# Rework of the QKV-to-attention hand-over in layer A: Q/K staging buffers, early cache loads, sample-query buffer, ring order, and the order of the first sample and prompt scores

A Trainium2 kernel in raw Bass, reviewed for correctness before it was run.

## The reference

~~~python
import math
import jax, jax.numpy as jnp
from jax import lax
import numpy as np
D_MODEL = 1024
BATCH = 1
SEQ = 512
DEPTH = 2
DEC_BATCH = 8
DEC_SEQ = 16
PAST_LEN = 1024
CHUNK = 64
Q_BLOCK = 128
N_A_LAYERS = max(1, DEPTH // 2)
N_B_LAYERS = DEPTH - N_A_LAYERS
DH_A = 64
H_A = D_MODEL // (2 * DH_A)
DV_A = 2 * DH_A
H_B = 16
DH_B = D_MODEL // H_B
D_FF = ((8 * D_MODEL + 3 * 256 - 1) // (3 * 256)) * 256
ROPE_THETA = 10000.0
EPS = 1e-6
kernel_name = 'yoco_diffattn_stickbreaking_stream_step'
def rms_norm(x, g):
    xf = x.astype(jnp.float32)
    y = xf * lax.rsqrt(jnp.mean(xf * xf, axis=-1, keepdims=True) + EPS)
    return (y * g.astype(jnp.float32)).astype(x.dtype)
def rope(x, pos):
    half = DH_A // 2
    inv = ROPE_THETA ** (-jnp.arange(half, dtype=jnp.float32) / half)
    ang = pos.astype(jnp.float32)[:, None] * inv[None, :]
    cos = jnp.cos(ang)[None, :, None, None, :]
    sin = jnp.sin(ang)[None, :, None, None, :]
    xf = x.astype(jnp.float32)
    x1, x2 = xf[..., :half], xf[..., half:]
    out = jnp.concatenate([x1 * cos - x2 * sin, x2 * cos + x1 * sin], axis=-1)
    return out.astype(x.dtype)
def diff_attention(q, k, v, lam, q_pos0):
    Tq, Tk = q.shape[1], k.shape[1]
    scale = DH_A ** -0.5
    outs = []
    for start in range(0, Tq, Q_BLOCK):
        stop = min(start + Q_BLOCK, Tq)
        last = q_pos0 + stop - 1
        k_end = min(Tk, (last // CHUNK + 1) * CHUNK)
        qb, kb, vb = q[:, start:stop], k[:, :k_end], v[:, :k_end]
        s = jnp.einsum('bqhcd,bkhcd->bhcqk', qb, kb).astype(jnp.float32) * scale
        q_chunk = (q_pos0 + jnp.arange(start, stop)) // CHUNK
        k_chunk = jnp.arange(k_end) // CHUNK
        mask = k_chunk[None, :] <= q_chunk[:, None]
        p = jax.nn.softmax(jnp.where(mask, s, -jnp.inf), axis=-1)
        w = p[:, :, 0] - lam * p[:, :, 1]
        outs.append(jnp.einsum('bhqk,bkhd->bqhd', w.astype(v.dtype), vb))
    return jnp.concatenate(outs, axis=1)
def stick_breaking_attention(q, k, v, q_pos0):
    Tq, Tk = q.shape[1], k.shape[1]
    scale = DH_B ** -0.5
    outs = []
    for start in range(0, Tq, Q_BLOCK):
        stop = min(start + Q_BLOCK, Tq)
        k_end = max(1, min(Tk, q_pos0 + stop - 1))
        qb, kb, vb = q[:, start:stop], k[:, :k_end], v[:, :k_end]
        z = jnp.einsum('bqhd,bkhd->bhqk', qb, kb).astype(jnp.float32) * scale
        q_pos = q_pos0 + jnp.arange(start, stop)
        mask = jnp.arange(k_end)[None, :] < q_pos[:, None]
        log_1m = jnp.where(mask, jax.nn.log_sigmoid(-z), 0.0)
        suffix = lax.cumsum(log_1m, axis=3, reverse=True) - log_1m
        a = jnp.where(mask, jnp.exp(jax.nn.log_sigmoid(z) + suffix), 0.0)
        outs.append(jnp.einsum('bhqk,bkhd->bqhd', a.astype(v.dtype), vb))
    return jnp.concatenate(outs, axis=1)
def swiglu(h, w_gate_up, w_down):
    gu = h @ w_gate_up
    g, u = gu[..., :D_FF], gu[..., D_FF:]
    return (jax.nn.silu(g) * u) @ w_down
def diff_attn_layer(h, past_k, past_v, pos0, w_qkv, g_q, g_k, lam_p, g_sub, w_o, lam_init):
    B, T, _ = h.shape
    nqk = H_A * 2 * DH_A
    qkv = h @ w_qkv
    q = qkv[..., :nqk].reshape(B, T, H_A, 2, DH_A)
    k = qkv[..., nqk:2 * nqk].reshape(B, T, H_A, 2, DH_A)
    v = qkv[..., 2 * nqk:].reshape(B, T, H_A, DV_A)
    pos = pos0 + jnp.arange(T, dtype=jnp.int32)
    q = rope(rms_norm(q, g_q), pos)
    k = rope(rms_norm(k, g_k), pos)
    k_all = k if past_k is None else jnp.concatenate([past_k, k], axis=1)
    v_all = v if past_v is None else jnp.concatenate([past_v, v], axis=1)
    lp = lam_p.astype(jnp.float32)
    lam = jnp.exp(jnp.sum(lp[0] * lp[1])) - jnp.exp(jnp.sum(lp[2] * lp[3])) + lam_init
    o = diff_attention(q, k_all, v_all, lam, pos0)
    o = rms_norm(o, g_sub) * (1.0 - lam_init)
    return o.reshape(B, T, H_A * DV_A) @ w_o, k, v
def shared_kv(x, kv_norm_g, w_kv_s):
    B, T, _ = x.shape
    kv = rms_norm(x, kv_norm_g) @ w_kv_s
    k = kv[..., :H_B * DH_B].reshape(B, T, H_B, DH_B)
    v = kv[..., H_B * DH_B:].reshape(B, T, H_B, DH_B)
    return k, v
def stick_breaking_layer(h, k_all, v_all, pos0, w_q, w_o):
    B, T, _ = h.shape
    q = (h @ w_q).reshape(B, T, H_B, DH_B)
    o = stick_breaking_attention(q, k_all, v_all, pos0)
    return o.reshape(B, T, H_B * DH_B) @ w_o
def trunk(x, past_k_a, past_v_a, past_k_s, past_v_s, pos0,
          norm_mix_g, norm_ffn_g, w_qkv_a, q_norm_g_a, k_norm_g_a, lambda_a, subln_g_a, w_o_a,
          kv_norm_g, w_kv_s, w_q_b, w_o_b, w_gate_up, w_down):
    new_k_a, new_v_a = [], []
    k_s_new = v_s_new = k_s_all = v_s_all = None
    for i in range(DEPTH):
        h = rms_norm(x, norm_mix_g[i])
        if i < N_A_LAYERS:
            pk = None if past_k_a is None else past_k_a[i]
            pv = None if past_v_a is None else past_v_a[i]
            lam_init = 0.8 - 0.6 * math.exp(-0.3 * i)
            mix, nk, nv = diff_attn_layer(h, pk, pv, pos0, w_qkv_a[i], q_norm_g_a[i], k_norm_g_a[i],
                                          lambda_a[i], subln_g_a[i], w_o_a[i], lam_init)
            new_k_a.append(nk)
            new_v_a.append(nv)
        else:
            if i == N_A_LAYERS:
                k_s_new, v_s_new = shared_kv(x, kv_norm_g, w_kv_s)
                if past_k_s is None:
                    k_s_all, v_s_all = k_s_new, v_s_new
                else:
                    k_s_all = jnp.concatenate([past_k_s, k_s_new], axis=1)
                    v_s_all = jnp.concatenate([past_v_s, v_s_new], axis=1)
            j = i - N_A_LAYERS
            mix = stick_breaking_layer(h, k_s_all, v_s_all, pos0, w_q_b[j], w_o_b[j])
        x = x + mix
        x = x + swiglu(rms_norm(x, norm_ffn_g[i]), w_gate_up[i], w_down[i])
    return x, jnp.stack(new_k_a), jnp.stack(new_v_a), k_s_new, v_s_new
def setup_inputs(seed: int = 0) -> dict:
    key = jax.random.key(seed)
    ks = jax.random.split(key, 20)
    def nrm(k, shape, scale=1.0):
        return jax.random.normal(k, shape, jnp.float32) * scale
    qkv_cols = 2 * H_A * 2 * DH_A + H_A * DV_A
    return {
        'x_prompt': nrm(ks[0], (BATCH, SEQ, D_MODEL)),
        'x_sample': nrm(ks[1], (DEC_BATCH, DEC_SEQ, D_MODEL)),
        'cache_k_a': nrm(ks[2], (N_A_LAYERS, DEC_BATCH, PAST_LEN, H_A, 2, DH_A)),
        'cache_v_a': nrm(ks[3], (N_A_LAYERS, DEC_BATCH, PAST_LEN, H_A, DV_A)),
        'cache_k_s': nrm(ks[4], (DEC_BATCH, PAST_LEN, H_B, DH_B)),
        'cache_v_s': nrm(ks[5], (DEC_BATCH, PAST_LEN, H_B, DH_B)),
        'norm_mix_g': 1.0 + nrm(ks[6], (DEPTH, D_MODEL), 0.02),
        'norm_ffn_g': 1.0 + nrm(ks[7], (DEPTH, D_MODEL), 0.02),
        'w_qkv_a': nrm(ks[8], (N_A_LAYERS, D_MODEL, qkv_cols), D_MODEL ** -0.5),
        'q_norm_g_a': 1.0 + nrm(ks[9], (N_A_LAYERS, DH_A), 0.02),
        'k_norm_g_a': 1.0 + nrm(ks[10], (N_A_LAYERS, DH_A), 0.02),
        'lambda_a': nrm(ks[11], (N_A_LAYERS, 4, DH_A), 0.1),
        'subln_g_a': 1.0 + nrm(ks[12], (N_A_LAYERS, DV_A), 0.02),
        'w_o_a': nrm(ks[13], (N_A_LAYERS, H_A * DV_A, D_MODEL), (H_A * DV_A) ** -0.5),
        'kv_norm_g': 1.0 + nrm(ks[14], (D_MODEL,), 0.02),
        'w_kv_s': nrm(ks[15], (D_MODEL, 2 * H_B * DH_B), D_MODEL ** -0.5),
        'w_q_b': nrm(ks[16], (N_B_LAYERS, D_MODEL, H_B * DH_B), D_MODEL ** -0.5),
        'w_o_b': nrm(ks[17], (N_B_LAYERS, H_B * DH_B, D_MODEL), (H_B * DH_B) ** -0.5),
        'w_gate_up': nrm(ks[18], (DEPTH, D_MODEL, 2 * D_FF), D_MODEL ** -0.5),
        'w_down': nrm(ks[19], (DEPTH, D_FF, D_MODEL), D_FF ** -0.5),
    }
def reference(x_prompt, x_sample, cache_k_a, cache_v_a, cache_k_s, cache_v_s,
              norm_mix_g, norm_ffn_g, w_qkv_a, q_norm_g_a, k_norm_g_a, lambda_a, subln_g_a, w_o_a,
              kv_norm_g, w_kv_s, w_q_b, w_o_b, w_gate_up, w_down):
    weights = (norm_mix_g, norm_ffn_g, w_qkv_a, q_norm_g_a, k_norm_g_a, lambda_a, subln_g_a, w_o_a,
               kv_norm_g, w_kv_s, w_q_b, w_o_b, w_gate_up, w_down)
    y_prompt, k_a_prompt, v_a_prompt, k_s_prompt, v_s_prompt = trunk(
        x_prompt, None, None, None, None, 0, *weights)
    past_len = cache_k_s.shape[1]
    y_sample, k_a_sample, v_a_sample, k_s_sample, v_s_sample = trunk(
        x_sample, cache_k_a, cache_v_a, cache_k_s, cache_v_s, past_len, *weights)
    return (y_prompt, y_sample, k_a_prompt, v_a_prompt, k_s_prompt, v_s_prompt,
            k_a_sample, v_a_sample, k_s_sample, v_s_sample)
_drawn_inputs = setup_inputs
def setup_inputs(seed=0):
    import zlib
    import numpy as np
    out = dict(_drawn_inputs(seed))
    spreads = {}
    factors = {'norm_ffn_g': 3.348,
     'q_norm_g_a': 3.154,
     'subln_g_a': 4.008,
     'kv_norm_g': 8.28,
     'cache_k_s': 4.686}
    for name, (base, spread) in spreads.items():
        noise = np.random.default_rng([zlib.crc32(name.encode()), seed]).standard_normal(out[name].shape)
        drawn = base * np.exp(spread * noise) if base else spread * noise
        out[name] = __import__('jax').numpy.asarray(drawn.astype(out[name].dtype))
    for name, factor in factors.items():
        out[name] = (out[name] * factor).astype(out[name].dtype)
    return out
~~~

## The kernel before

This version passed the check below.

Parts that the change does not touch are left out, as marked.

~~~python
from contextlib import ExitStack
import numpy as np
import concourse.bass as bass
from concourse import mybir
F32 = mybir.dt.float32
F32R = mybir.dt.float32r
BF16 = mybir.dt.bfloat16
ALU = mybir.AluOpType
ACT = mybir.ActivationFunctionType
AX = mybir.AxisListType
P = 128
D = 1024
KT = D // P
SEQ, DEC_B, DEC_T, PAST = 512, 8, 16, 1024
TOK = SEQ + DEC_B * DEC_T
TT = TOK // P
HALF = TOK // 2
DH = 64
D_FF = ((8 * D + 3 * 256 - 1) // (3 * 256)) * 256
UC = 256
QB = SEQ // P
G = 2
KEYS = PAST + DEC_T
N_PAIRS = DEC_B * G
EPS = 1e-6
LAM_INIT = 0.2
SCALE = DH ** -0.5
NEG = -2.0 ** 100
CHUNKS = [8, 8, 6]
assert sum(CHUNKS) * P == D_FF
H = P // 2
M_QA, M_Q0, M_Q1, M_KA, M_KB, M_S, M_N = np.cumsum([0, P, P, P, H, H, DEC_T]).tolist()
C_ID, C_SEL, C_A, C_B, C_B0, C_COS, C_SIN, C_N = np.cumsum([0, P, 64, 1, 1, DEC_B, TT * 32, TT * 32]).tolist()
S_G, S_SUB, S_QK, S_LAM, S_N = np.cumsum([0, 5 * KT, 1, 2 * DH, 4 * DH]).tolist()
G_MIX0, G_FFN0, G_KV, G_MIX1, G_FFN1 = range(5)
class Chain:
    def __init__(self, eng, sem):
        self.eng, self.sem, self.n = eng, sem, 0
    def link(self, ins):
        ins.then_inc(self.sem, 1)
        self.n += 1
        self.eng.wait_ge(self.sem, self.n)
def program(nc, a_x, a_w, a_ka, a_va, a_ks, a_vs, a_masks, a_const, a_small, o_y, o_ka, o_va, o_ks, o_vs):
    with ExitStack() as ctx:
        def sem(name):
            return ctx.enter_context(nc.semaphore(name))
        def sb(stack, name, shape, dt=F32):
            return stack.enter_context(nc.sbuf_tensor(name, shape, dt))
# ... lines 49 to 77 left out
            sb(s, "pad_h2", [P, 4096])
            h2_hi = sb(s, "h2_hi", [P, KT, TOK], F32R)
            sb(s, "pad_o", [P, 4 * KT * UC + 2 * KT * TOK + KT * SEQ + 256])
            o_hi = sb(s, "o_hi", [P, KT, TOK], F32R)
            o_lo = sb(s, "o_lo", [P, KT, TOK], F32R)
        with ExitStack() as s:
            sb(s, "pad_w", [P, 4096 + KT * TOK])
            kv = [[sb(s, f"kv{i}{h}", [P, KT * UC]) for i in (1, 2)] for h in range(2)]
            pp0 = sb(s, "pp0", [P, 2, SEQ])
            qs = sb(s, "qs", [P, 2, KT, 2 * DEC_T])
            pw0 = sb(s, "pw0", [P, 2, SEQ + 4])
            sel = sb(s, "sel", [P, 64])
            sp_b = sb(s, "sp_b", [P, PAST + P])
            sw = sb(s, "sw", [P, KEYS + 8])
            pp1 = sb(s, "pp1", [P, 2, SEQ])
            pw1 = sb(s, "pw1", [P, 2, SEQ + 4])
            wt = sb(s, "wt", [P, 2, 2 * QB, P])
            sp1 = sb(s, "sp1", [P, PAST + P])
            sb(s, "pad_a", [P, 152])
# ... lines 97 to 144 left out
        ps = ctx.enter_context(nc.psum_tensor("ps", [P, 8, 512], F32))
# ... lines 146 to 167 left out
        UNITS = u0
# ... lines 169 to 272 left out
        class PairNorm(Norm):
# ... lines 274 to 337 left out
            def add(self, pool, t):
                pool.wait_ge(mix["sq"], self.i * KT + t + 1)
                if t == 1:
                    nc.gpsimd.tensor_tensor(total, sq2[:, 0, :], sq2[:, 1, :], ALU.add).then_inc(mix["sum"], 1)
                elif t > 1:
                    pool.wait_ge(mix["sum"], self.i * (KT - 1) + t - 1)
                    nc.gpsimd.tensor_tensor(total, total, sq2[:, t % 2, :], ALU.add).then_inc(mix["sum"], 1)
        def wide(x):
            return x[:, :, :].rearrange("p k c -> p (k c)").rearrange("p (k c) -> p k c", k=KT // 2)
# ... lines 347 to 351 left out
        def first_unit(pe, h_ready):
            for i in range(KT // 2):
                pe.wait_ge(*((piece["lo"], i + 1) if i < 3 else (lo_done, 1)))
                pe.wait_ge(h_ready[0], i + 1)
                for t in range(TT):
                    last = token_product(t, 0, i)
                    if i == KT // 2 - 1:
                        last.then_inc(mm, 1)
        def token_unit(pe, ph, j, ev, free=None, k_done=None, between=None):
            pe.wait_ge(lo_done, split_count(ph, j))
            for t in range(TT):
                if j % 2 == 0 and j > 0:
                    pe.wait_ge(ev, (j // 2 - 1) * TT + t + 1)
                elif j == 0 and free is not None:
                    free(t)
                for i in range(KT // 2):
                    last = token_product(t, j % 2, i)
                    if k_done is not None and t == TT - 1 and i < KT // 2 - 1:
                        last.then_inc(k_done, 1)
                last.then_inc(mm, 1)
                if between is not None:
                    between(t)
        def token_evac(act, ph, m, dst, ev, before=None):
            for t in range(TT):
                if before is not None:
                    before(t)
                act.wait_ge(mm, tiles_before(ph, 2 * m + 1) + (t + 1))
                nc.scalar.activation(dst(t), ps[:, t, :], ACT.Copy, scale=rstd_col[:, t:t + 1]).then_inc(ev, 1)
        def quarter(n):
            return work[:, 2 * n:2 * n + 2, :].rearrange("p a n -> p (a n)")\
                .rearrange("p (t c) -> p t c", t=TT)
        stage = work[:, 0:4, :].rearrange("p a n -> p (a n)").rearrange("p (t c) -> p t c", t=TT)
        rot, swp = quarter(2), quarter(3)
        NH = TT * UC // DH
        sumsq, rstd = st[:, 8:8 + NH], st[:, 32:32 + NH]
        def half_stage(j):
            return stage[:, :, j % 2 * UC:(j % 2 + 1) * UC]
        def qk_transposes(pe, j):
            pe.wait_ge(qk["rot"], j + 1)
            if j > 0:
                pe.wait_ge(qk["tev"], j)
            for n in range(2):
                for t in range(TT):
                    out = ps[:, 5 + n, t * P:(t + 1) * P] if t < QB else ps[:, 7, n * P:(n + 1) * P]
                    last = nc.tensor.transpose(out, rot[:, t, n * P:(n + 1) * P], ident)
            last.then_inc(qk["tr"], 1)
        def qk_square(act, j):
            act.wait_ge(qk["ev"], (j // 2 + 1) * TT)
            if j > 0:
                act.wait_ge(qk["rot"], j)
            nc.scalar.activation(swp, half_stage(j), ACT.Square).then_inc(qk["sq"], 1)
        def qk_root(act, j):
            act.wait_ge(qk["ms"], j + 1)
            nc.scalar.activation(rstd, sumsq, ACT.Ln, bias=eps, scale=1.0 / DH).then_inc(qk["ln"], 1)
            act.wait_ge(qk["ln"], j + 1)
            nc.scalar.activation(rstd, rstd, ACT.Exp, scale=-0.5).then_inc(qk["rstd"], 1)
        def qk_tevac(act, j):
            act.wait_ge(qk["tr"], j + 1)
            nc.scalar.activation(qkp[:, bass.ds(j * 2, 2), :], ps[:, 5:7, :], ACT.Copy)
            nc.scalar.activation(qks[:, bass.ds(j * 2, 2), :],
                                 ps[:, 7, 0:2 * P].rearrange("p (n c) -> p n c", n=2), ACT.Copy)\
                .then_inc(qk["tev"], 1)
        def qk_dve(dve, ch, j):
            which, part = j // 4, half_stage(j)
            dve.wait_ge(qk["sq"], j + 1)
            nc.vector.tensor_reduce(sumsq, swp.rearrange("p t (h d) -> p t h d", d=DH), AX.X, ALU.add)\
                .then_inc(qk["ms"], 1)
# ... lines 419 to 422 left out
            if j > 0:
                dve.wait_ge(qk["tr"], j)
            if j > 4:
                dve.wait_ge(qk["stored"], (j - 4) * 16)
            h4 = UC // DH
            def v(x, lo, hi):
# ... lines 429 to 433 left out
            ch.link(nc.vector.tensor_tensor(v(swp, 32, DH), v(part, 0, 32), tab(rope_s, 32, DH), ALU.mult))
            nc.vector.tensor_tensor(rot, rot, swp, ALU.add).then_inc(qk["rot"], 1)
        def slot(m, k):
            return (k + KT - 2) % KT if m is o_lo else k
# ... lines 438 to 552 left out
        N_F = sum(CHUNKS)
# ... lines 554 to 869 left out
                    residual_dve(dve, d, lambda e: split_lo(e, d, 4, 0), hook, ch, f == 1)
        def flat(x):
            return x[:, :, :].rearrange("p k c -> p (k c)")
        work_flat = flat(work)
        x_flat = flat(xT)
        ring = {"x0": x_flat[:, 0:2048], "x1": x_flat[:, 2048:4096],
                "work0": work_flat[:, 0:2048], "work1": work_flat[:, 2048:4096],
                "extra": extra[:, :], "raw1": w_raw[:, 1, :, :].rearrange("p k c -> p (k c)"),
                "w_hi0": kv[0][0][:, :], "w_lo0": kv[1][0][:, :], "w_hi1": kv[0][1][:, :], "w_lo1": kv[1][1][:, :]}
        RING_A = ("x0 x1 extra work0 work1 raw1 w_hi0 w_lo0", "x0 x1 w_hi1 w_lo1 extra work0 work1 raw1 w_hi0 w_lo0")
        RING_B = ("x0 x1 extra raw1 w_hi0 w_lo0", "x0 x1 work0 work1 w_hi1 w_lo1 extra raw1 w_hi0 w_lo0")
        PLACES = RING_A[1].split()
        cache_order = [("k", 0)]
        for n in range(N_PAIRS):
            cache_order += [("k", n + 1), ("v", n)] if n + 1 < N_PAIRS else [("v", n)]
        cache_order = [(kind, n, h) for kind, n in cache_order for h in range(2)]
        swt = [swt0[:, :].rearrange("p (k c) -> p k c", k=KT),
               work_flat[:, 4096:5120].rearrange("p (k c) -> p k c", k=KT)]
        STEPS = KT * QB
        B_N, B_O, B_SUB, B_PT, B_PS, B_PV = 2, 3, 3, (4, 3), 5, 7
        OT_C, WN_C = 2 * P, 3 * P
        landing = sems("ring", "r0 r1 r2 r3 r4 r5 r6 r7 r8 r9 nz")
        class Attention:
            def __init__(self, layer, ka, va):
# ... lines 894 to 899 left out
                              (" pu pz u p pd" if self.b else " pm nm rl sq sh sl ms ln rstd y"))
                self.s.update(landing)
                self.cleared = G if self.b else 0
                self.pp = (pp0, pp1 if self.b else pp1_a)
                self.pw = (pw0, pw1 if self.b else pw1_a)
                self.sp = (sp_b if self.b else sp_a, sp1)
                self.p = self.s["p" if self.b else "x"]
                self.maps = 2 if self.b else 1
                self.pt_banks = 2 if self.b else 1
                self.place = dict(zip(cache_order, names))
                self.before = {o: [x for x in cache_order[:i] if self.place[x] == self.place[o]]
                               for i, o in enumerate(cache_order)}
            @staticmethod
            def bank(n):
                return B_PS if n == 0 else 0
            def z(self, n):
                b = self.bank(n)
                return ps[:, b:b + 3, :].rearrange("p b c -> p (b c)")[:, 0:KEYS]
            def piece(self, kind, n, h):
                name = self.place[kind, n, h]
                earlier = list(ta.place.values()).count(name) if self.b else 0
                return ring[name], (self.s[f"r{PLACES.index(name)}"],
                                    16 * (earlier + len(self.before[kind, n, h]) + 1))
            def last_used(self, name):
                kind, n, h = [x for x in cache_order if self.place[x] == name][-1]
                return self.s[kind + "used"], 2 * n + h + 1
# ... lines 926 to 929 left out
            def wait(eng, which, value):
                if value > 0:
                    eng.wait_ge(which, value)
            def loads(self, sp_, part, free):
                s = self.s
                for o in cache_order[part]:
# ... lines 936 to 961 left out
                return [(k, r) for k in (2 * n - 1, 2 * n) if k >= 0 for r in range(2) if len(self.blocks(k, r))]
            def blocks(self, k, r):
                n = k % QB + 1
                return [(c, j) for c in range(self.maps) for j in range(n)][4 * r:4 * r + 4]
            def pe_ps(self, k):
                pe, s = nc.tensor, self.s
                t, i = divmod(k, QB)
                n = (i + 1) * P
                self.wait(pe, s["pz" if self.b else "px"], k)
                if k == 1:
                    pe.wait_ge(s["x"], 1)
                for c in range(2):
                    d = slice(c * DH, (c + 1) * DH)
                    nc.tensor.matmul(ps[:, B_PS + c, 0:n], qkp[d, t, i * P:(i + 1) * P], qkp[d, KT + t, 0:n],
                                     start=True, stop=False, skip_group_check=True)
                for h, q, m in ((0, M_Q0, M_KB), (1, M_Q1, M_KB)) if self.b else ((1, M_QA, M_KA),):
                    keys = slice(n - P + h * H, n - P + (h + 1) * H)
                    for c in range(2):
                        d = slice(c * DH, (c + 1) * DH)
# ... lines 981 to 983 left out
            def pe_pt(self, k, r):
# ... lines 985 to 987 left out
                if k == 0 and not self.b:
                    pe.wait_ge(qk["ev"], 6 * TT)
                self.copied(pe, self.rounds(k) + r + 1 - self.pt_banks)
                if self.pt_bank(k, r) == B_O:
# ... lines 992 to 1005 left out
                    for c in range(self.maps):
                        last = nc.tensor.matmul(ps[c * m:(c + 1) * m, B_PV, q],
                                                v5[:, j, t * P + c * m:t * P + (c + 1) * m],
                                                wt[:, k % 2, c * (i + 1) + j, :], start=j == 0, stop=j == i,
                                                skip_group_check=True)
                last.then_inc(s["pv"], 1)
            def pe_s(self, n, part=range(2)):
                pe, s = nc.tensor, self.s
                b, g = divmod(n, G)
                q = qs[:, b % 2]
                if 0 in part:
                    pe.wait_ge(s["q"], self.queries(n))
                    self.wait(pe, s["x"], n)
                if n == 0:
                    pe.wait_ge(s["pz" if self.b else "px"], 1)
                for h in part:
                    self.wait(pe, s[("wev", "wne")[h]], n)
                    kh, landed = self.piece("k", n, h)
                    kh = kh.rearrange("p (t c) -> p t c", t=4)
                    pe.wait_ge(*landed)
                    for t in range(4):
                        last = nc.tensor.matmul(ps[self.rows(t), self.bank(n) + h, :], q[:, 4 * g + t, :], kh[:, t, :],
                                                start=True, stop=True, skip_group_check=True)
                    last.then_inc(s["kused"], 1)
# ... lines 1030 to 1042 left out
            def pe_w1(self, n):
                pe, s, g = nc.tensor, self.s, n % G
                pe.wait_ge(self.p, n + 1)
                if n == 0:
                    pe.wait_ge(*((kq["qev"], KT - 1) if self.b else (qk["ev"], 6 * TT - 2)))
                for k in range(4):
                    last = nc.tensor.transpose(ps[:, 0, k * P:(k + 1) * P], self.sp[g][:, k * P:(k + 1) * P], ident)
# ... lines 1050 to 1294 left out
            def act_b(self, act, first, stored):
# ... lines 1296 to 1336 left out
                for t in range(6, KT):
                    self.act_hi(t)
            def dve_pm(self, ch, k):
                s, p, n = self.s, k % 2, (k % QB + 1) * P
                nc.vector.wait_ge(s["ps"], k + 1)
                self.wait(nc.vector, s["px"], k - 1)
                nc.vector.tensor_reduce(st[:, 8 + 2 * p:10 + 2 * p], ps[:, B_PS:B_PS + 2, 0:n], AX.X, ALU.min)\
                    .then_inc(s["pm"], 1)
            def dve_comb(self, ch, k):
                s, p, n = self.s, k % 2, (k % QB + 1) * P
                nc.vector.wait_ge(s["px"], k + 1)
                self.wait(nc.vector, s["pt"], k - 1)
                l, r = st[:, 12 + 2 * p:14 + 2 * p], st[:, 56 + 2 * p:58 + 2 * p]
# ... lines 1350 to 1352 left out
                nc.vector.scalar_tensor_tensor(w, self.pp[p][:, 0, 0:n], r[:, 0:1], w, ALU.mult, ALU.add)\
                    .then_inc(s["pw"], 1)
            def dve_prod(self, ch, k, between=None):
                s, p, n = self.s, k % 2, (k % QB + 1) * P
                nc.vector.wait_ge(s["pu"], k + 1)
# ... lines 1358 to 1361 left out
                if between is not None:
                    between()
                nc.vector.wait_ge(s["pz"], k + 1)
                x = self.pp[p][:, :, 0:n]
                nc.vector.tensor_tensor(x, x, self.pw[p][:, :, SEQ - n + 1:SEQ + 1], ALU.mult).then_inc(s["pw"], 1)
            def queries(self, n):
                return n // G + (2 if self.b and n > 0 else 1)
            def dve_q(self, b, tiles=slice(0, KT)):
                s = self.s
                self.wait(nc.vector, s["s"], 2 * b - 2)
                new = slice(b * DEC_T, (b + 1) * DEC_T)
                for c in range(2):
                    rows_ = slice(c * DH, (c + 1) * DH)
                    last = nc.vector.tensor_scalar(qs[rows_, b % 2, tiles, c * DEC_T:(c + 1) * DEC_T],
                                                   qks[rows_, tiles, new], 1.0, None, ALU.mult)
                last.then_inc(s["q"], 1)
            def dve_sm(self, n):
                s, g = self.s, n % G
                nc.vector.wait_ge(s["s"], n + 1)
                nc.vector.tensor_reduce(st[:, 16 + g:17 + g], self.z(n), AX.X, ALU.min).then_inc(s["nm"], 1)
            def dve_rl(self, n):
                s, g = self.s, n % G
                nc.vector.wait_ge(s["x"], n + 1)
# ... lines 1385 to 1422 left out
                for t in ((slice(0, 2), slice(2, 4)), (slice(4, 8),))[g]:
                    x = slot(o_lo, t.start)
                    last = nc.vector.tensor_tensor(o_lo[:, x:x + t.stop - t.start, SEQ:TOK], qks[:, t, :],
                                                   o_hi[:, t, SEQ:TOK].bitcast(F32), ALU.subtract)
                last.then_inc(self.s["los"], 1)
            def prompt_ready(self, k):
                return self.s["lo"], k + 1
            def sample_ready(self, k):
                return self.s["los"], 1 if k < KT // 2 else 2
            def dve_a(self, dve, ch, begin, ended, first, stored):
                s = self.s
                for w in begin:
                    dve.wait_ge(*w)
                ch.link(nc.vector.memset(qs[:, :, :, :], 0.0))
                self.dve_q(0)
                self.dve_pm(ch, 0)
                self.dve_comb(ch, 0)
                self.dve_sm(0)
                dve.wait_ge(*ended)
                nc.vector.tensor_scalar(sel[:, :], const[:, C_SEL:C_SEL + 64], coef, None, ALU.mult)
                for n in range(N_PAIRS):
                    k = 2 * n
                    self.dve_pm(ch, k + 1)
                    self.dve_w2(n)
                    self.dve_wn(n)
                    if n > 0:
                        self.dve_o(n - 1)
# ... lines 1450 to 1463 left out
                    if n % 2 == 1 and n > 1:
                        self.sub_y((n - 3) // 2)
                dve.wait_ge(*self.last_used("w_lo0"))
                split_lo(dve, first, 0, 0)
                dve.wait_ge(s["pvs"], N_PAIRS)
# ... lines 1469 to 1478 left out
                self.dve_lo(5)
                self.dve_lo(6)
                self.dve_los(0)
                self.dve_lo(7)
                self.sub_y(9)
                self.dve_los(1)
            def dve_b_begin(self, dve, ch):
                nc.vector.memset(pw0[:, :, SEQ:SEQ + 4], 1.0)
                nc.vector.memset(sw[:, KEYS:KEYS + 4], 1.0)
                ch.link(nc.vector.memset(qs[:, :, :, :], 0.0))
                dve.wait_ge(kq["qev"], KT // 2)
                self.dve_q(0, slice(0, KT // 2))
                self.dve_prod(ch, 0)
            def dve_new(self, n):
                self.dve_wn(n)
                if n > 0:
                    self.dve_o(n - 1)
            def dve_b(self, dve, ch, first, stored):
                dve.wait_ge(kq["qev"], KT)
                nc.vector.memset(pw1[:, :, SEQ:SEQ + 4], 1.0)
                self.dve_q(0, slice(KT // 2, KT))
                for n in range(N_PAIRS):
# ... lines 1501 to 1508 left out
                    if n + 1 < N_PAIRS:
                        self.dve_sprod(ch, n + 1)
                dve.wait_ge(*self.last_used("w_lo0"))
                split_lo(dve, first, 0, 0)
                dve.wait_ge(self.s["pvs"], N_PAIRS)
# ... lines 1514 to 1591 left out
        def kq_dve(dve, ph, ev, tile0, scale, last, ahead=None, rooted=None, between=None):
            row = rstd_row.rearrange("p (a c) -> p a c", a=1)
            for j in range(4):
# ... lines 1595 to 1600 left out
                for n in range(2):
                    if j == 3 and n == 1 and between is not None:
                        between()
                    dve.wait_ge(mm, tiles_before(ph, j) + (n + 1))
                    t, b = tile0 + 2 * j + n, 2 * n
                    nc.vector.scalar_tensor_tensor(qkp[:, t:t + 1, 0:HALF], ps[:, b:b + 1, 0:HALF], scale,
# ... lines 1607 to 1609 left out
                    nc.vector.scalar_tensor_tensor(qks[:, t:t + 1, :], ps[:, b + 1:b + 2, SEQ - HALF:HALF], scale,
                                                   row[:, :, SEQ:TOK], ALU.mult, ALU.mult).then_inc(ev, 1)
        norms = {"mix0": Norm(G_MIX0, 0, col_n=0), "ffn0": PairNorm(G_FFN0, 0, 0, 0),
                 "kv": Norm(G_KV, 1, row_n=1, col_n=1), "ffn1": PairNorm(G_FFN1, 1, 2, KT * 4)}
# ... lines 1614 to 1617 left out
        def _(sp_):
# ... lines 1619 to 1626 left out
            def load_units(u0, u1):
                with sp_.Fori(0, (u1 - u0) // 2) as i:
                    for k in range(2):
                        load(i * 2 + (u0 + k), k)
            def load_x(tiles, name):
                sp_.dma_start(xT[:, tiles, :], a_x[:, tiles, :]).then_inc(loaded[name], 16)
            for i in range(4):
                sp_.dma_start(w_raw[:, 0, 2 * i:2 * i + 2, :].rearrange("p k c -> p (k c)"),
# ... lines 1635 to 1637 left out
                if i == 0:
                    sp_.dma_start(small[:, :], a_small).then_inc(loaded["small"], 16)
            load_x(slice(4, 6), "x2")
            load_x(slice(6, 8), "x3")
            load(1, 1)
            sp_.dma_start(const[:, :], a_const).then_inc(loaded["const"], 16)
            sp_.dma_start(v5[:, 0, 0:M_N], a_masks).then_inc(loaded["masks"], 16)
            u_a, u_b = units["oa"][0], units["ob"][0]
            load_units(2, 4)
            ta.loads(sp_, slice(0, 3), {r: [(norm["lo"], KT), (norm["sq"], KT)] for r in ("x0", "x1")})
            load_units(4, u_a)
            ta.loads(sp_, slice(3, 5), {"work0": [(qk["stored"], 64), (qk["tr"], 8)]})
            load(u_a, 0)
            ta.loads(sp_, slice(5, None), {"raw1": [(lo_done, splits[u_a - 1])],
                                           "w_hi0": [(mm, tiles_before("qkv", 11))],
                                           "w_hi1": [(mm, tiles_before("oa", 0))]})
            sp_.wait_ge(*ta.last_used("raw1"))
            load(u_a + 1, 1)
            sp_.wait_ge(*ta.last_used("x1"))
            for i in range(4):
                sp_.dma_start(xT[:, 2 * i:2 * i + 2, :], a_x[:, 2 * i:2 * i + 2, :]).then_inc(loaded[f"x{i}"], 16)
            u_v = units["vs"][0]
            for u in range(u_a + 2, u_v):
                load(u, u % 2)
            sp_.wait_ge(x_done, KT * 4)
            sp_.dma_start(o_y, xT[:, :, :]).then_inc(kept, 16)
            for u in range(u_v, u_b + 1):
                load(u, u % 2)
            tb.loads(sp_, slice(0, None), {"x0": [(kept, 16), (mix1["lo"], KT)], "raw1": [(lo_done, splits[u_b - 1])],
                                           "w_hi0": [(mm, tiles_before("qb", 3))],
                                           "work0": [(mm, tiles_before("ob", 0))]})
            sp_.wait_ge(*tb.last_used("raw1"))
            load(u_b + 1, 1)
            sp_.wait_ge(*tb.last_used("x1"))
            for i in range(4):
                sp_.dma_start(xT[:, 2 * i:2 * i + 2, :], o_y[:, 2 * i:2 * i + 2, :]).then_inc(loaded[f"x{i}"], 16)
            for u in range(u_b + 2, UNITS):
                load(u, u % 2)
            for i in range(3):
                sp_.wait_ge(x_done, KT * 7 + 2 * i + 2)
                sp_.dma_start(o_y[:, 2 * i:2 * i + 2, :], xT[:, 2 * i:2 * i + 2, :]).then_inc(stored, 16)
            sp_.wait_ge(x_done, KT * 8 - 1)
            sp_.dma_start(o_y[:, KT - 2, :], xT[:, KT - 2, :]).then_inc(stored, 16)
            for h in range(2):
                sp_.wait_ge(x_done, KT * 8 + h)
                tokens = slice(h * HALF, (h + 1) * HALF)
                sp_.dma_start(o_y[:, KT - 1, tokens], xT[:, KT - 1, tokens]).then_inc(stored, 16)
            sp_.wait_ge(stored, 96)
        @block.gpsimd
        def _(pool):
            for j in range(4, 8):
                pool.wait_ge(qk["rot"], j + 1)
                settle(pool)
                nc.gpsimd.dma_start(o_ka[:, (j - 4) * UC:(j - 3) * UC].rearrange("(t p) c -> p t c", p=P), rot)\
                    .then_inc(qk["stored"], 16)
            for j in range(4):
                if j == 2:
                    ta.pad(pool, 0, (mm, tiles_before("qkv", 11)))
                pool.wait_ge(qk["ev"], (5 + j // 2) * TT)
                settle(pool)
                nc.gpsimd.dma_start(o_va[:, j * UC:(j + 1) * UC].rearrange("(t p) c -> p t c", p=P),
                                    v5[:, :, j * UC:(j + 1) * UC]).then_inc(qk["vstored"], 16)
            ta.pad(pool, 1, (mm, tiles_before("oa", 0)))
            ffn_pool(pool, 0, norms["ffn0"])
            pool.wait_ge(kq["kev"], KT)
            nc.gpsimd.dma_start(o_ks[:, :, 0:SEQ], qkp[:, KT:2 * KT, :]).then_inc(kq["stored"], 16)
            nc.gpsimd.dma_start(o_ks[:, :, SEQ:TOK], qks[:, KT:2 * KT, :]).then_inc(kq["stored"], 16)
            pool.wait_ge(kq["vev"], 2 * TT)
            nc.gpsimd.dma_start(o_vs.rearrange("(t p) c -> p t c", p=P), v5[:, :, :]).then_inc(kq["stored"], 16)
            tb.pad(pool, 0, (mm, tiles_before("qb", 3)))
            tb.pad(pool, 1, (mm, tiles_before("ob", 0)))
            ffn_pool(pool, 1, norms["ffn1"])
        @block.scalar
        def _(act):
            first = norms["mix0"]
            nc.scalar.preload_act_table_set("natural_log_exp_and_others")
            first_hi(act, 0)
            act.wait_ge(setup["small"], 1)
            x_tile = [(loaded[n], 16) for n in ("tile0", "x0", "tile2", "x1", "x2", "x2", "x3", "x3")]
            for i in range(4):
# ... lines 1718 to 1725 left out
            act.wait_ge(loaded["masks"], 16)
            nc.scalar.activation(steps[:, :], v5[:, 0, 0:M_S], ACT.Copy)
            nc.scalar.activation(ones_r[:, :], ones[:, :], ACT.Copy)
            nc.scalar.activation(new_mask[:, :], v5[:, 0, M_S:M_N], ACT.Copy).then_inc(setup["const"], 1)
            split_hi(act, "qkv", 2, 0)
            first.root(act, 5)
            act.wait_ge(setup["lam"], 1)
            nc.scalar.activation(st[:, 4:6], st[:, 4:6], ACT.Exp).then_inc(setup["lam"], 1)
            act.wait_ge(norm["cols"], 2)
            token_evac(act, "qkv", 0, lambda t: stage[:, t, :], qk["ev"])
            for m in range(1, 5):
                a, b = 2 * m - 2, 2 * m - 1
                qk_square(act, a)
                qk_root(act, a)
                split_hi(act, "qkv", 2 * m + 1, 1)
                qk_square(act, b)
                qk_root(act, b)
                split_hi(act, "qkv", 2 * m + 2, 0)
                qk_tevac(act, a)
                if m < 4:
                    act.wait_ge(qk["rot"], b + 1)
                    token_evac(act, "qkv", m, lambda t: stage[:, t, :], qk["ev"])
                else:
                    token_evac(act, "qkv", m, lambda t: v5[:, t, 0:2 * UC], qk["ev"])
                qk_tevac(act, b)
            split_hi(act, "qkv", 11, 1)
            act.wait_ge(mm, tiles_before("qkv", 11))
            token_evac(act, "qkv", 5, lambda t: v5[:, t, 2 * UC:4 * UC], qk["ev"],
                       lambda t: ta.act_px(0) if t == 0 else ta.act_sx(0) if t == 2 else None)
            ta.act_a(act, [(mm, tiles_before("oa", 0)), (qk["stored"], 64)], "oa", [(qk["vstored"], 64)])
            residual_act(act, "oa", lambda a: first_his(a, "g00", range(4)), pair_act(0))
            ffn_act(act, 0, norms["ffn0"], whole_act(norms["kv"], X_F0 - KT))
            for j in range(4):
                split_hi(act, "ks", j + 1, 1 - j % 2)
                if j == 0:
                    nc.scalar.preload_act_table_set("natural_log_exp_and_others")
                    norms["kv"].root(act, 4)
                    act.wait_ge(norm["cols"], 4)
# ... lines 1764 to 1778 left out
        def _(dve):
# ... lines 1780 to 1785 left out
            nc.vector.tensor_scalar(gsub, small[:, S_SUB:S_SUB + 1], 1.0 - LAM_INIT, None, ALU.mult)\
                .then_inc(setup["small"], 1)
            for i in range(4):
                first_lo(dve, i)
# ... lines 1790 to 1797 left out
            ch.link(nc.vector.tensor_tensor(tmp, l4[:, :, 0, :], l4[:, :, 1, :], ALU.mult))
            nc.vector.tensor_reduce(st[:, 4:6], tmp, AX.X, ALU.add).then_inc(setup["lam"], 1)
            dve.wait_ge(loaded["const"], 16)
            dve.wait_ge(setup["small"], 1)
            cos = const[:, C_COS:C_SIN].rearrange("p (t d) -> p t d", t=TT)
            sin = const[:, C_SIN:C_N].rearrange("p (t d) -> p t d", t=TT)
            for w in range(2):
# ... lines 1805 to 1809 left out
                last = nc.vector.tensor_tensor(rope_s[:, w, :, 32:64], sin, g[0], ALU.mult)
            last.then_inc(setup["done"], 1)
            dve.wait_ge(setup["lam"], 2)
            ch.link(nc.vector.scalar_tensor_tensor(lam, st[:, 4:5], LAM_INIT, st[:, 5:6], ALU.add, ALU.subtract))
            nc.vector.tensor_scalar(neg_lam, lam, -1.0, None, ALU.mult)
            nc.vector.scalar_tensor_tensor(coef, const[:, C_B:C_B + 1], lam, const[:, C_A:C_A + 1],
                                           ALU.mult, ALU.add)
            dve.wait_ge(setup["done"], 1)
            split_lo(dve, "qkv", 2, 0)
            for m in range(1, 5):
                qk_dve(dve, ch, 2 * m - 2)
                split_lo(dve, "qkv", 2 * m + 1, 1)
                qk_dve(dve, ch, 2 * m - 1)
                split_lo(dve, "qkv", 2 * m + 2, 0)
            split_lo(dve, "qkv", 11, 1)
            ta.dve_a(dve, ch, [(mm, tiles_before("qkv", 11)), (qk["tev"], 8)], (mm, tiles_before("oa", 0)), "oa", [(qk["vstored"], 64)])
            residual_dve(dve, "oa", lambda e: first_los(e, "g00", range(4)), pair_dve(norms["ffn0"]), x_back=32)
            ffn_dve(dve, ch, 0, norms["ffn0"], whole_dve(norms["kv"]))
            kq_dve(dve, "ks", kq["kev"], KT, 1.0, False, rooted=norms["kv"].rooted)
            for j in range(4):
                split_lo(dve, "vs", j + 1, 1 - j % 2)
            for t in range(KT):
                dve.wait_ge(mix1["hi"], t + 1)
                dve.wait_ge(*((mm, tiles_before("vs", 3)) if t < KT // 2 else (mix1["free"], t - KT // 2 + 1)
                              if t < KT - 1 else (mm, tiles_before("qb", 0))))
                nc.vector.scalar_tensor_tensor(h_lo[:, t, :], xT[:, t, :], norms["kv"].g(t, G_MIX1),
# ... lines 1836 to 1838 left out
                   between=lambda: tb.dve_sprod(ch, 0))
            tb.dve_b(dve, ch, "ob", [(kq["stored"], 48)])
            residual_dve(dve, "ob", lambda e: first_los(e, "g10", range(4)), pair_dve(norms["ffn1"]), x_back=48)
            ffn_dve(dve, ch, 1, norms["ffn1"], nothing)
        @block.tensor
        def _(pe):
            first_unit(pe, norms["mix0"].ready)
            token_unit(pe, "qkv", 1, qk["ev"], between=lambda t: norms["mix0"].pe(pe, 5) if t == 1 else None)
            pe.wait_ge(loaded["const"], 16)
            for j in range(2, 11):
                token_unit(pe, "qkv", j, qk["ev"])
                if j < 10:
                    qk_transposes(pe, j - 2)
            pe.wait_ge(qk["tev"], 8)
            pe.wait_ge(setup["const"], 1)
            ta.pe_ps(0)
            token_unit(pe, "qkv", 11, qk["ev"], between=lambda t: ta.pe_s(0) if t == 1 else None)
            ta.pe_a(pe)
            output_pe(pe, "oa", 0, ta.prompt_ready, ta.sample_ready, lambda k: ta.sub_pe(8) if k == 1 else ta.sub_pe(9) if k == 3 else None)
            ffn_pe(pe, 0, X_OA, norms["ffn0"])
            kq_pe(pe, "ks", kq["kev"], h_hi, h_lo, norms["kv"].ready, mid=lambda: norms["kv"].pe(pe, 4))
            for j in range(4):
                token_unit(pe, "vs", j, kq["vev"], k_done=mix1["free"] if j == 3 else None,
                           free=lambda t: pe.wait_ge(kq["kev"], KT - (t < 2)))
            kq_pe(pe, "qb", kq["qev"], h2_hi, h_lo, (mix1["lo"], 0),
                  frees0=[[(kq["vev"], TT + 2)], [(kq["vev"], TT + 4)]],
# ... lines 1865 to 1902 left out
def kernel(x_prompt, x_sample, cache_k_a, cache_v_a, cache_k_s, cache_v_s, norm_mix_g, norm_ffn_g, w_qkv_a,
# ... lines 1904 to 1938 left out
    args = [nc.dram_tensor(n, a.shape, mybir.dt.from_np(a.dtype), kind="ExternalInput").ap()
            for n, a in ins.items()]
    args += [nc.dram_tensor(f"out_{n}", s, F32, kind="ExternalOutput").ap() for n, s in outs.items()]
# ... lines 1942 to 1952 left out
~~~

## The change

The Q/K staging, rotation and scratch views move from `work` into `v5`, which is idle until the V columns are evacuated. This lets two more cache pieces land in `work` before the QKV weights finish streaming. Layer A's sample queries move into the unused tail of `xT`, so the first sample score can run inside QKV unit 10, with the first prompt score following in unit 11. The ring order, the free conditions and the residual reload waits are adjusted to match.

~~~diff
--- before.py
+++ after.py
@@ -83,9 +83,9 @@
         with ExitStack() as s:
             sb(s, "pad_w", [P, 4096 + KT * TOK])
             kv = [[sb(s, f"kv{i}{h}", [P, KT * UC]) for i in (1, 2)] for h in range(2)]
             pp0 = sb(s, "pp0", [P, 2, SEQ])
-            qs = sb(s, "qs", [P, 2, KT, 2 * DEC_T])
+            qs_b = sb(s, "qs_b", [P, 2, KT, 2 * DEC_T])
             pw0 = sb(s, "pw0", [P, 2, SEQ + 4])
             sel = sb(s, "sel", [P, 64])
             sp_b = sb(s, "sp_b", [P, PAST + P])
             sw = sb(s, "sw", [P, KEYS + 8])
@@ -377,12 +377,11 @@
                     before(t)
                 act.wait_ge(mm, tiles_before(ph, 2 * m + 1) + (t + 1))
                 nc.scalar.activation(dst(t), ps[:, t, :], ACT.Copy, scale=rstd_col[:, t:t + 1]).then_inc(ev, 1)
         def quarter(n):
-            return work[:, 2 * n:2 * n + 2, :].rearrange("p a n -> p (a n)")\
-                .rearrange("p (t c) -> p t c", t=TT)
-        stage = work[:, 0:4, :].rearrange("p a n -> p (a n)").rearrange("p (t c) -> p t c", t=TT)
-        rot, swp = quarter(2), quarter(3)
+            return v5[:, :, n * UC:(n + 1) * UC]
+        stage = v5[:, :, 2 * UC:4 * UC]
+        rot, swp = quarter(0), quarter(1)
         NH = TT * UC // DH
         sumsq, rstd = st[:, 8:8 + NH], st[:, 32:32 + NH]
         def half_stage(j):
             return stage[:, :, j % 2 * UC:(j % 2 + 1) * UC]
@@ -875,9 +874,9 @@
         ring = {"x0": x_flat[:, 0:2048], "x1": x_flat[:, 2048:4096],
                 "work0": work_flat[:, 0:2048], "work1": work_flat[:, 2048:4096],
                 "extra": extra[:, :], "raw1": w_raw[:, 1, :, :].rearrange("p k c -> p (k c)"),
                 "w_hi0": kv[0][0][:, :], "w_lo0": kv[1][0][:, :], "w_hi1": kv[0][1][:, :], "w_lo1": kv[1][1][:, :]}
-        RING_A = ("x0 x1 extra work0 work1 raw1 w_hi0 w_lo0", "x0 x1 w_hi1 w_lo1 extra work0 work1 raw1 w_hi0 w_lo0")
+        RING_A = ("x0 x1 extra work0 work1 raw1", "x0 x1 w_hi0 w_lo0 w_hi1 w_lo1 extra work0 work1 raw1")
         RING_B = ("x0 x1 extra raw1 w_hi0 w_lo0", "x0 x1 work0 work1 w_hi1 w_lo1 extra raw1 w_hi0 w_lo0")
         PLACES = RING_A[1].split()
         cache_order = [("k", 0)]
         for n in range(N_PAIRS):
@@ -905,8 +904,9 @@
                 self.sp = (sp_b if self.b else sp_a, sp1)
                 self.p = self.s["p" if self.b else "x"]
                 self.maps = 2 if self.b else 1
                 self.pt_banks = 2 if self.b else 1
+                self.qs = qs_b if self.b else x_flat[:, 4096:4608].rearrange("p (b t c) -> p b t c", b=2, t=KT)
                 self.place = dict(zip(cache_order, names))
                 self.before = {o: [x for x in cache_order[:i] if self.place[x] == self.place[o]]
                                for i, o in enumerate(cache_order)}
             @staticmethod
@@ -967,9 +967,9 @@
                 pe, s = nc.tensor, self.s
                 t, i = divmod(k, QB)
                 n = (i + 1) * P
                 self.wait(pe, s["pz" if self.b else "px"], k)
-                if k == 1:
+                if k == (1 if self.b else 0):
                     pe.wait_ge(s["x"], 1)
                 for c in range(2):
                     d = slice(c * DH, (c + 1) * DH)
                     nc.tensor.matmul(ps[:, B_PS + c, 0:n], qkp[d, t, i * P:(i + 1) * P], qkp[d, KT + t, 0:n],
@@ -1011,14 +1011,14 @@
                 last.then_inc(s["pv"], 1)
             def pe_s(self, n, part=range(2)):
                 pe, s = nc.tensor, self.s
                 b, g = divmod(n, G)
-                q = qs[:, b % 2]
+                q = self.qs[:, b % 2]
                 if 0 in part:
                     pe.wait_ge(s["q"], self.queries(n))
                     self.wait(pe, s["x"], n)
-                if n == 0:
-                    pe.wait_ge(s["pz" if self.b else "px"], 1)
+                if n == 0 and self.b:
+                    pe.wait_ge(s["pz"], 1)
                 for h in part:
                     self.wait(pe, s[("wev", "wne")[h]], n)
                     kh, landed = self.piece("k", n, h)
                     kh = kh.rearrange("p (t c) -> p t c", t=4)
@@ -1371,9 +1371,9 @@
                 self.wait(nc.vector, s["s"], 2 * b - 2)
                 new = slice(b * DEC_T, (b + 1) * DEC_T)
                 for c in range(2):
                     rows_ = slice(c * DH, (c + 1) * DH)
-                    last = nc.vector.tensor_scalar(qs[rows_, b % 2, tiles, c * DEC_T:(c + 1) * DEC_T],
+                    last = nc.vector.tensor_scalar(self.qs[rows_, b % 2, tiles, c * DEC_T:(c + 1) * DEC_T],
                                                    qks[rows_, tiles, new], 1.0, None, ALU.mult)
                 last.then_inc(s["q"], 1)
             def dve_sm(self, n):
                 s, g = self.s, n % G
@@ -1428,17 +1428,19 @@
             def prompt_ready(self, k):
                 return self.s["lo"], k + 1
             def sample_ready(self, k):
                 return self.s["los"], 1 if k < KT // 2 else 2
+            def dve_a_begin(self, dve, ch):
+                ch.link(nc.vector.memset(self.qs[:, :, :, :], 0.0))
+                dve.wait_ge(qk["tev"], 8)
+                self.dve_q(0)
             def dve_a(self, dve, ch, begin, ended, first, stored):
                 s = self.s
+                self.dve_sm(0)
+                self.dve_pm(ch, 0)
                 for w in begin:
                     dve.wait_ge(*w)
-                ch.link(nc.vector.memset(qs[:, :, :, :], 0.0))
-                self.dve_q(0)
-                self.dve_pm(ch, 0)
                 self.dve_comb(ch, 0)
-                self.dve_sm(0)
                 dve.wait_ge(*ended)
                 nc.vector.tensor_scalar(sel[:, :], const[:, C_SEL:C_SEL + 64], coef, None, ALU.mult)
                 for n in range(N_PAIRS):
                     k = 2 * n
@@ -1484,9 +1486,9 @@
                 self.dve_los(1)
             def dve_b_begin(self, dve, ch):
                 nc.vector.memset(pw0[:, :, SEQ:SEQ + 4], 1.0)
                 nc.vector.memset(sw[:, KEYS:KEYS + 4], 1.0)
-                ch.link(nc.vector.memset(qs[:, :, :, :], 0.0))
+                ch.link(nc.vector.memset(self.qs[:, :, :, :], 0.0))
                 dve.wait_ge(kq["qev"], KT // 2)
                 self.dve_q(0, slice(0, KT // 2))
                 self.dve_prod(ch, 0)
             def dve_new(self, n):
@@ -1643,18 +1645,20 @@
             sp_.dma_start(const[:, :], a_const).then_inc(loaded["const"], 16)
             sp_.dma_start(v5[:, 0, 0:M_N], a_masks).then_inc(loaded["masks"], 16)
             u_a, u_b = units["oa"][0], units["ob"][0]
             load_units(2, 4)
-            ta.loads(sp_, slice(0, 3), {r: [(norm["lo"], KT), (norm["sq"], KT)] for r in ("x0", "x1")})
+            x_free = [(norm["lo"], KT), (norm["sq"], KT)]
+            ta.loads(sp_, slice(0, 5), {"x0": x_free, "x1": x_free, "work0": [(norm["sum"], KT - 1)]})
             load_units(4, u_a)
-            ta.loads(sp_, slice(3, 5), {"work0": [(qk["stored"], 64), (qk["tr"], 8)]})
             load(u_a, 0)
             ta.loads(sp_, slice(5, None), {"raw1": [(lo_done, splits[u_a - 1])],
                                            "w_hi0": [(mm, tiles_before("qkv", 11))],
                                            "w_hi1": [(mm, tiles_before("oa", 0))]})
             sp_.wait_ge(*ta.last_used("raw1"))
             load(u_a + 1, 1)
+            sp_.wait_ge(*ta.last_used("x0"))
             sp_.wait_ge(*ta.last_used("x1"))
+            sp_.wait_ge(ta.s["s"], N_PAIRS)
             for i in range(4):
                 sp_.dma_start(xT[:, 2 * i:2 * i + 2, :], a_x[:, 2 * i:2 * i + 2, :]).then_inc(loaded[f"x{i}"], 16)
             u_v = units["vs"][0]
             for u in range(u_a + 2, u_v):
@@ -1731,8 +1735,9 @@
             first.root(act, 5)
             act.wait_ge(setup["lam"], 1)
             nc.scalar.activation(st[:, 4:6], st[:, 4:6], ACT.Exp).then_inc(setup["lam"], 1)
             act.wait_ge(norm["cols"], 2)
+            act.wait_ge(setup["const"], 1)
             token_evac(act, "qkv", 0, lambda t: stage[:, t, :], qk["ev"])
             for m in range(1, 5):
                 a, b = 2 * m - 2, 2 * m - 1
                 qk_square(act, a)
@@ -1744,15 +1749,18 @@
                 qk_tevac(act, a)
                 if m < 4:
                     act.wait_ge(qk["rot"], b + 1)
                     token_evac(act, "qkv", m, lambda t: stage[:, t, :], qk["ev"])
+                    qk_tevac(act, b)
                 else:
+                    qk_tevac(act, b)
+                    act.wait_ge(qk["stored"], 64)
                     token_evac(act, "qkv", m, lambda t: v5[:, t, 0:2 * UC], qk["ev"])
-                qk_tevac(act, b)
             split_hi(act, "qkv", 11, 1)
             act.wait_ge(mm, tiles_before("qkv", 11))
+            ta.act_sx(0)
             token_evac(act, "qkv", 5, lambda t: v5[:, t, 2 * UC:4 * UC], qk["ev"],
-                       lambda t: ta.act_px(0) if t == 0 else ta.act_sx(0) if t == 2 else None)
+                       lambda t: ta.act_px(0) if t == 2 else None)
             ta.act_a(act, [(mm, tiles_before("oa", 0)), (qk["stored"], 64)], "oa", [(qk["vstored"], 64)])
             residual_act(act, "oa", lambda a: first_his(a, "g00", range(4)), pair_act(0))
             ffn_act(act, 0, norms["ffn0"], whole_act(norms["kv"], X_F0 - KT))
             for j in range(4):
@@ -1820,10 +1828,11 @@
                 qk_dve(dve, ch, 2 * m - 2)
                 split_lo(dve, "qkv", 2 * m + 1, 1)
                 qk_dve(dve, ch, 2 * m - 1)
                 split_lo(dve, "qkv", 2 * m + 2, 0)
+            ta.dve_a_begin(dve, ch)
             split_lo(dve, "qkv", 11, 1)
-            ta.dve_a(dve, ch, [(mm, tiles_before("qkv", 11)), (qk["tev"], 8)], (mm, tiles_before("oa", 0)), "oa", [(qk["vstored"], 64)])
+            ta.dve_a(dve, ch, [(mm, tiles_before("qkv", 11))], (mm, tiles_before("oa", 0)), "oa", [(qk["vstored"], 64)])
             residual_dve(dve, "oa", lambda e: first_los(e, "g00", range(4)), pair_dve(norms["ffn0"]), x_back=32)
             ffn_dve(dve, ch, 0, norms["ffn0"], whole_dve(norms["kv"]))
             kq_dve(dve, "ks", kq["kev"], KT, 1.0, False, rooted=norms["kv"].rooted)
             for j in range(4):
@@ -1844,16 +1853,16 @@
         def _(pe):
             first_unit(pe, norms["mix0"].ready)
             token_unit(pe, "qkv", 1, qk["ev"], between=lambda t: norms["mix0"].pe(pe, 5) if t == 1 else None)
             pe.wait_ge(loaded["const"], 16)
-            for j in range(2, 11):
+            for j in range(2, 9):
                 token_unit(pe, "qkv", j, qk["ev"])
-                if j < 10:
-                    qk_transposes(pe, j - 2)
+                qk_transposes(pe, j - 2)
+            token_unit(pe, "qkv", 9, qk["ev"], between=lambda t: qk_transposes(pe, 7) if t == 2 else None)
             pe.wait_ge(qk["tev"], 8)
             pe.wait_ge(setup["const"], 1)
-            ta.pe_ps(0)
-            token_unit(pe, "qkv", 11, qk["ev"], between=lambda t: ta.pe_s(0) if t == 1 else None)
+            token_unit(pe, "qkv", 10, qk["ev"], between=lambda t: ta.pe_s(0) if t == 0 else None)
+            token_unit(pe, "qkv", 11, qk["ev"], between=lambda t: ta.pe_ps(0) if t == 0 else None)
             ta.pe_a(pe)
             output_pe(pe, "oa", 0, ta.prompt_ready, ta.sample_ready, lambda k: ta.sub_pe(8) if k == 1 else ta.sub_pe(9) if k == 3 else None)
             ffn_pe(pe, 0, X_OA, norms["ffn0"])
             kq_pe(pe, "ks", kq["kev"], h_hi, h_lo, norms["kv"].ready, mid=lambda: norms["kv"].pe(pe, 4))
~~~

## The check

The check is the build for the chip, then a run in the instruction-level simulator with its race detector on. The run must end, and the outputs must be finite and agree with the reference within bounds. The ways it can end:

A. it passes
B. a data race: two accesses to the same memory (SBUF, PSUM or DRAM) that nothing orders, a PSUM bank conflict among them
C. a semaphore race: a wait that different increments can meet, or an increment or clear that is not ordered with a wait and can change what the wait sees
D. deadlock or hang: instructions wait on each other for ever, whether the build finds the cycle, the simulator stops, or the run times out
E. NaN or inf turns up in an output or on the way
F. wrong values: finite, but they differ from the reference by more than the check allows
G. a read of memory that was never written or still holds another tile's data, or an access out of bounds
H. the build refuses the kernel: no space, an operand or instruction that the hardware rules do not allow, or a check of the builder such as low-precision accumulation
I. the chip stops the program with an error

## The review, before the run

**`v5` as staging.** The masks land in `v5[:, 0, 0:528]`, since M_N = 528. The new `stage` starts at column 512, so it overlaps the last 16 mask columns. ACT now executes `act.wait_ge(setup["const"], 1)` before `token_evac` 0, and that increment sits on the `new_mask` copy, the last mask read. `swp` and `rot` are written later still, behind `qk["ev"]` and `qk["sq"]`.

At m = 4, V overwrites columns 0:512, which hold `rot` and `swp`.
- PE and DVE use is closed by moving `qk_tevac(act, b)` ahead. It waits for `tr` 8, and PE issues that only after `rot` 8.
- The four DMA reads of `rot` are closed by `act.wait_ge(qk["stored"], 64)`, which is 4 × 16.
- At m = 5, columns 512:1024 are overwritten; the last `stage` read also precedes `rot` 8.

The strided views keep three free dimensions, as `half_stage` already had.

**Sample queries in `x_flat[:, 4096:4608]`.** The size is 2·8·32 = 512. Ring places x0 and x1 end at 4096, so nothing overlaps. The memset follows all Q/K work on DVE, long after `xT` was read. The reload of `xT` now waits for `ta.s["s"]` = 16, so every `pe_s` has read its queries. It also waits for both x places.

**PSUM banks 5 to 7.** The skill's PSUM page requires different engines to be kept apart on a bank and quadrant. The order is now as follows:
1. Transposes, then `tev` 8, which PE waits for before unit 10.
2. `pe_s(0)`, then `dve_sm(0)`, then `act_sx(0)`, which raises `x`.
3. `pe_ps(0)`, which waits `x` ≥ 1 because the test became `k == (1 if self.b else 0)`.
4. `dve_pm(0)`, `act_px(0)`, then `pe_ps(1)` on `px` ≥ 1.

Dropping the `px` wait in `pe_s(0)` for layer A is therefore right. `pe_w1(0)` still waits `ev` ≥ 28, so banks 0 to 2 are evacuated. `pe_s(1)` comes behind it through `wev`. Layer B keeps its old waits.

**Deadlock.** The critical chain is unit 11 tile 0, then `pe_ps(0)` waiting on `x`.
- `act_sx(0)` needs unit 10 complete and `nm` 1.
- `dve_sm(0)` needs `split_lo` 11 finished and `s` 1.
- `split_hi` 11 needs unit 9 and the m = 4 evacuation. That evacuation needs the stores, which need `rot` 8.
- `pe_s(0)` needs `q` 1, and `dve_a_begin` raises it after `tev` 8 and before `split_lo` 11.
- `transposes(7)` inside unit 9 needs `rot` 8, which depends on nothing later on PE.

No cycle appears. `dve_comb` and `act_px` still write `pw0` and `pp0` only after unit 10 completes.

**Ring.** There are 64 pieces: 6 initial, five cycles of 10, then 8.
- The nearest reuse is index 6 over index 0, k2 over k0, which `pe_s(0)` frees early. Most reuse distances are 10.
- First uses of w_hi0 (index 8) and w_hi1 (index 10) keep their `mm` conditions.
- w_hi0 and w_lo0 are now last used by k15. DVE waits for w_lo0 after its loop. The matching ACT wait is in omitted code.
- `PLACES` only renumbers semaphores, consistently for both layers.

**Least trusted place.** This is the early load under `"work0": [(norm["sum"], KT - 1)]`. Seven sums free the squares, but they do not show that PE has read the total. The wait is sufficient only if the total, and the lambda scratch `tmp`, lie outside `work`. That code is not shown. `PairNorm` uses separate names `sq2` and `total`, and a wait on `sum` fits squares in `work` with the total elsewhere. `tmp` would also conflict if it were a view of `swp` or `rot`, which now sit on the masks.

Numerics do not change: same operations, same dtypes, other addresses.

Chances: A 80, B 10, C 1, D 4, E 1, F 1, G 1, H 2, I 0.

Forecast: A

## The result

The version passed the check. It also gave the right result on a Trainium2 chip.

## Which parts matter

Each of these was run through the same check:

- the change without its part at lines 1647 to 1735 (from `ta.loads(sp_, slice(0, 3), {r: [(norm["lo"], KT), (norm["sq"], KT)] fo`) of the kernel before: failed with a data race ("RaceCondition: Single-core race (core 0) / READ(xT) without proper synchronization with prior op WRITE(xT) that updates in_x3 to 32, but this READ only waited on in_x3 >= 16. The prior op is SDMA packets on HWDGE queue of SP (qSPDynamicHW) engines 0,1,2,3,4,5,6,7,8,9,10,11,12,13,14,15 (#93 on engine 0). / Prior Instruction I-240 :  SP DMACopy out=[dt.float32@xT_set+3840:[[5120, 128], [1, 1280]]] in=[dt.float32@in_x_set+3840:[[5120, 128], [1, 1280]]] queue=qSPDynamicHW mode=Copy oob_is_err=True cce_op=AluOpType.bypass single_packet=False ant_dge_precooked")

## Why

The change passed, so the account is which waits carry it. One run with a part left out decides one of them. The others rest on the code and on the pass.

**Queries in the tail of `xT`.** `self.qs` for layer A is `x_flat[:, 4096:4608]`. `xT` holds 8 × 640 = 5120 columns per partition, and the fourth reload (`i` = 3) writes tiles 6 and 7, columns 3840 to 5119. That reload covers all the queries.

`sp_.wait_ge(ta.s["s"], N_PAIRS)` holds the reload until the sixteenth sample score is done. The run without the part at lines 1647 to 1735 failed here: the second write of `in_x3` (to 32), from offset 3840 in `xT`, raced with a read that had only seen 16. The reader is not named in the printed message. The query reads of `pe_s` are the ones that fit, since the first readers of `xT` are long finished, the ring reads of x1 (columns 2048 to 4095) lie behind the x1 wait that this run kept, and the residual is passed `x_back=32`.

The ring shows that the old waits do not suffice. This assumes the first string of `RING_A` is used once and the second repeats; the code that builds `names` is left out.
- Before: 64 = 8 + 5 × 10 + 6. x0 and x1 last held pieces 58 and 59, which are k15. Waiting for x1 then meant that `pe_s(15)` had read its cached keys.
- After: 64 = 6 + 5 × 10 + 8. x0 and x1 last hold pieces 56 and 57, which are v13, and raw1 last holds k14. Neither wait counts `pe_s(15)`, so neither shows by itself that it has read its queries; where PE issues v13 relative to it is in left-out code.

On the same count, x0 gives (`vused`, 27) and x1 gives (`vused`, 28). The added x0 wait is then implied by the x1 wait.

**Staging in `v5`.** V of unit pair 4 overwrites columns 0:512, which hold `rot` and `swp`. `qk_tevac(act, b)` now comes first and waits for `tr` 8, so the transposes have read `rot`. `act.wait_ge(qk["stored"], 64)` counts the four stores of 16 each. Omitting the second would leave the last store of `rot` unordered against V (not run); the first three are already ordered, since DVE waits for `stored` 48 before it writes `rot` for j = 7.

**Score banks.** `pe_s(0)` and `pe_ps(0)` both write from bank 5. The order is `pe_s(0)`, `dve_sm(0)`, `act_sx(0)`, then `pe_ps(0)` behind `k == (1 if self.b else 0)`. Had the test stayed `k == 1`, `pe_ps(0)` could overwrite scores still being read (not run).

**No cycle.** On PE, `pe_s(0)` stands in unit 10 and `pe_ps(0)` in unit 11 after tile 0. `pe_ps(0)` waits for `x`, which ACT raises in `act_sx(0)`, placed before the last evacuation. That needs unit 10 and `dve_sm(0)`, and both come before `pe_ps(0)` is needed. The transposes of j = 7 inside unit 9 wait for `rot` 8 and `tev` 7, and nothing later on PE feeds either.

**Not settled.** The left-out part bundles the early loads into `work`, the waits before the reload and, by its line range, the wait on `setup["const"]`. Only its first failure is shown. It does not tell whether `act.wait_ge(setup["const"], 1)` or the x0 wait is needed alone. That `norm["sum"]` at 7 frees `work` also rests on the pass, because the squares' placement is left out.

## On a chip

Little is left open for this version, since it is reported to give the right result on a Trainium2 chip. One right run does not prove order where timing could hide a race; by the Trainium skill's page "DMA: Bandwidth & Descriptors", DMA engines do not wait on semaphores themselves, so a wait has to stand on the issuing sequencer before the DMA is dispatched. That such a wait stands before the reload rests on the code and on the simulator's race detector.

## The review in hindsight

The forecast was right. The step that a run bears out is: "The reload of `xT` now waits for `ta.s["s"]` = 16, so every `pe_s` has read its queries." The left-out-part run failed with a race on exactly that reload, so the part holding this wait was shown to matter.

The review also worked the ring out correctly, with k15 now in w_hi0 and w_lo0. It did not carry that one step further: k15 had left x0 and x1, so the old x1 wait no longer counted `pe_s(15)`, which reads the queries last. It stated "It also waits for both x places". On the same count the x0 wait is implied by the x1 wait, so it adds nothing.

It put least trust in the early load under `norm["sum"]`. The pass did not bear the doubt out, and the code that would settle it by reading is left out. The place where a missing wait was shown to fail was the reload.

## What to carry to other kernels

When a buffer moves into the idle part of another one, list every later writer of the host buffer and check that each waits for the new tenant's last reader; here the reload of `xT` raced once the part holding that wait was left out. When the order of a ring changes, recompute what each "last used" wait proves, since a wait that used to cover other readers by accident may stop doing so. For a DMA that overwrites on-chip data, check that the waits its issuing engine makes first show the last reader to be done, directly or through a chain that can be traced.
